# A change to a kernel

A Trainium2 kernel in Tile. Each change is traced through the code before it is run; then its result is given, and at the end why.

## The inputs

From the reference program:

~~~python
D_MODEL = 1024
BATCH = 1
SEQ = 1024
DEPTH = 1
N_META = 16
CHUNK = 128
RET_HEADS = 4
RET_DK = 128
RET_DV = 128
DSA_HEADS = 8
DSA_DH = 64
IDX_HEADS = 8
IDX_DH = 64
TOPK_MAX = 256
D_FF = 4 * D_MODEL
N_BUCKETS = 32
MAX_DISTANCE = 128
ROPE_BASE = 10000.0
EPS = 1e-6
NEG = -1e30
RET_W = RET_HEADS * RET_DV
DSA_W = DSA_HEADS * DSA_DH
D_MIX = RET_W + DSA_W
COL_SIZES = (RET_HEADS * RET_DK, RET_HEADS * RET_DK, RET_W, RET_W,
             DSA_W, DSA_DH, DSA_DH, IDX_HEADS * IDX_DH, IDX_DH, IDX_HEADS)
D_IN = sum(COL_SIZES)
SPLIT_POINTS = tuple(int(v) for v in np.cumsum(COL_SIZES)[:-1])
kernel_name = "hymba_retention_dsa_hybrid"
_drawn_inputs = setup_inputs
def setup_inputs(seed: int = 0) -> dict:
    key = jax.random.key(seed)
    ks = jax.random.split(key, 12)
    f32 = jnp.float32
    nrm = lambda k, s: jax.random.normal(k, s, dtype=f32)
    return {
        "x": nrm(ks[0], (BATCH, SEQ, D_MODEL)),
        "meta_tokens": nrm(ks[1], (N_META, D_MODEL)),
        "norm1_w": 1.0 + 0.02 * nrm(ks[2], (DEPTH, D_MODEL)),
        "w_in": nrm(ks[3], (DEPTH, D_MODEL, D_IN)) * D_MODEL ** -0.5,
        "ret_norm_w": 1.0 + 0.02 * nrm(ks[4], (DEPTH, RET_W)),
        "q_norm_w": 1.0 + 0.02 * nrm(ks[5], (DEPTH, DSA_DH)),
        "k_norm_w": 1.0 + 0.02 * nrm(ks[6], (DEPTH, DSA_DH)),
        "rel_bias": 0.5 * nrm(ks[7], (N_BUCKETS, DSA_HEADS)),
        "w_out": nrm(ks[8], (DEPTH, D_MIX, D_MODEL)) * D_MIX ** -0.5,
        "norm2_w": 1.0 + 0.02 * nrm(ks[9], (DEPTH, D_MODEL)),
        "w_ff1": nrm(ks[10], (DEPTH, D_MODEL, D_FF)) * D_MODEL ** -0.5,
        "w_ff2": nrm(ks[11], (DEPTH, D_FF, D_MODEL)) * D_FF ** -0.5,
    }
def setup_inputs(seed=0):
    import zlib
    import numpy as np
    out = dict(_drawn_inputs(seed))
    spreads = {}
    factors = {'norm1_w': 2.797, 'ret_norm_w': 6.895, 'q_norm_w': 8.0, 'k_norm_w': 8.0, 'norm2_w': 3.298}
    for name, (base, spread) in spreads.items():
        noise = np.random.default_rng([zlib.crc32(name.encode()), seed]).standard_normal(out[name].shape)
        drawn = base * np.exp(spread * noise) if base else spread * noise
        out[name] = __import__('jax').numpy.asarray(drawn.astype(out[name].dtype))
    for name, factor in factors.items():
        out[name] = (out[name] * factor).astype(out[name].dtype)
    return out
~~~

## The kernel

This version passes the check below. Parts that the changes do not touch are left out, as marked.

~~~python
from contextlib import ExitStack
import numpy as np
import concourse.bass as bass
import concourse.tile as tile
from concourse import mybir
from concourse._compat import with_exitstack
F32 = mybir.dt.float32
F32R = mybir.dt.float32r
BF = mybir.dt.bfloat16
I32 = mybir.dt.int32
AF = mybir.ActivationFunctionType
ALU = mybir.AluOpType
PSUM = bass.MemoryType.PSUM
DRAM = bass.MemoryType.DRAM
D = 1024
T = 1024
NM = 16
NB = 8
NK = NM + T
FF = 4096
NF = FF // 128
EPS = 1e-6
BIG = 1e30
TOPK = 256
# ... lines 25 to 30 stand in the diff
    inv = (np.float32(10000.0) ** (-np.arange(64, dtype=np.float32) / np.float32(64))).astype(np.float32)
    ang = (pos[:, None] * inv[None, :]).astype(np.float64)
    cos = np.zeros((128, 9, 64), np.float32)
    sin = np.zeros((128, 9, 64), np.float32)
    for b in range(9):
        a = ang[NM + 128 * b:NM + 128 * b + 128] if b < 8 else ang[:NM]
        cos[:len(a), b] = np.cos(a)
        sin[:len(a), b] = np.sin(a)
    lg = np.log(1.0 - 2.0 ** (-5.0 - np.arange(4)))
    i = np.arange(128)
    sc = 128.0 ** -0.5
    dec = np.zeros((128, 4, 128), np.float32)
    vec = np.zeros((128, 3, 4), np.float32)
    for h in range(4):
        dec[:, h] = np.exp(-lg[h] * 128.0) * (i[None, :] >= i[:, None])
        vec[:, 0, h] = np.exp(lg[h] * (i + 1.0))
        vec[:, 1, h] = np.exp(lg[h] * (127.0 - i)) * sc
        vec[:NM, 2, h] = np.exp(lg[h] * (15.0 - i[:NM])) * sc
    gam = [float(np.exp(lg[h] * 128)) for h in range(4)]
    L = WIN + 127
# ... lines 51 to 57 left out
    ident = np.eye(128, dtype=np.float32)
    pack = np.concatenate([a.reshape(128, -1) for a in (cos, sin, dec, vec)], axis=1)
    return ident, np.ascontiguousarray(pack), hot, gam
def chunks(n, c0=0):
    k = -(-n // 512)
    out = []
    for j in range(k):
        a, b = (n * j // k) // 2 * 2, (n * (j + 1) // k) // 2 * 2
        out.append((c0 + a, b - a))
    return out
@with_exitstack
def layer(ctx, tc, x, meta, norm1_w, w_in, ret_w, q_w, k_w, rel, w_out, norm2_w, w1, w2,
          ident_d, pack_d, hot_d, out, gam, dbg=None):
    nc = tc.nc
    dbg = dbg or (lambda name, ap: None)
    const = ctx.enter_context(tc.tile_pool(name="const", bufs=1))
    wp = ctx.enter_context(tc.tile_pool(name="wp", bufs=1))
    small = ctx.enter_context(tc.tile_pool(name="small", bufs=2))
# ... lines 76 to 81 left out
    big = stage.enter_context(tc.tile_pool(name="p1", bufs=1))
    pp = ctx.enter_context(tc.tile_pool(name="pp", bufs=2, space=PSUM))
    dr = ctx.enter_context(tc.tile_pool(name="dr", bufs=1, space=DRAM))
    def psA():
        return pp.tile([128, 512], F32, tag="A", name="psA", bufs=3)
    def psB():
        return pp.tile([128, 512], F32, tag="R", name="psB", bufs=5)
    psC = psD = psB
    p2 = {}
    def page(shape, dt, name):
        return pg.tile(shape, dt, tag="pg", name=name, bufs=8)
    def page_b(shape, dt, name):
        return p2["p"].tile(shape, dt, tag="pgb", name=name, bufs=4)
    def u_page(name):
        return page([128, 4, 512], F32R, name)
    nrows = [3]
    def row(name, shape=(128, D)):
        return big.tile(list(shape), F32, tag="row", name=name, bufs=nrows[0])
    def bcast(src, n):
        return bass.AP(tensor=src.tensor, offset=src.offset, ap=[[0, 128], [1, n]])
    ident = const.tile([128, 128], F32, name="ident")
    nc.sync.dma_start(ident, ident_d)
    nrow = const.tile([128, D], F32, name="nrow", tag="nrow")
    nc.sync.dma_start(nrow, bcast(norm1_w, D))
# ... lines 106 to 111 left out
    def rsqrt(ms, k, f=1.0, P=128):
        y = small.tile([128, k], F32, name="rs_y", tag=f"rsy{k}", bufs=6)
        nc.gpsimd.tensor_tensor(y[:P], ms, epst[f][:P, :k], op=ALU.add)
        nc.gpsimd.tensor_tensor(y[:P], y[:P], nhalf[:P, :k], op=ALU.pow)
        return y
    def norm_T(src, P, dst, u=None):
        ss = small.tile([128, 1], F32, name="ss")
        if u is None:
            u = row("u")
        nc.scalar.activation(u[:P, :D], src, AF.Square, scale=D ** -0.5, accum_out=ss[:P])
        r = rsqrt(ss[:P], 1, 1.0, P)
        nc.vector.scalar_tensor_tensor(u[:P, :D], src, r[:P], nrow[:P], op0=ALU.mult, op1=ALU.mult)
        for dg in range(2):
            tp = psB().rearrange("p (a b) -> p a b", a=4)
            for a in range(4):
                d = 4 * dg + a
                nc.tensor.transpose(tp[:, a, :P], u[:P, 128 * d:128 * d + 128], ident[:P, :P])
            hi, lo = dst(dg)
            nc.scalar.activation(hi, tp[:, :, :P], AF.Copy)
            nc.vector.tensor_tensor(lo, tp[:, :, :P], hi.bitcast(F32), op=ALU.subtract)
# ... lines 132 to 134 left out
    for b in (1, 2):
        xin[b] = px.tile([128, D], F32, tag="iq", name="xt", bufs=2)
    uth, utl = [], []
    for t in range(2):
        uth.append([u_page(f"uh{t}{g}") for g in range(2)])
        utl.append([u_page(f"ul{t}{g}") for g in range(2)])
    jk = big.tile([128, 128], BF, name="jk")
    jk_top = big.tile([128, NK], BF, name="jk_top")
    jk_cnt = big.tile([128, NM + 640], BF, name="jk_cnt")
    umh = const.tile([128, 8, NM], F32R, name="umh")
    uml = const.tile([128, 8, NM], F32R, name="uml")
    def load_x(b):
        xt = xin.get(b)
        if xt is None:
            xt = row("xt")
        nc.sync.dma_start(xt[:, :D], x[128 * b:128 * b + 128, :])
# ... lines 151 to 158 stand in the diff
        if alt:
            altc[0] += 1
        (nc.vector if alt and altc[0] % 2 else nc.gpsimd).tensor_tensor(shl, raw, shp.bitcast(F32), op=ALU.subtract)
        return hi, lo
    def load_cols(src, slices, d0=0, nd=8, alt=False):
        n = sum(w for _, w in slices)
        hs, ls = [], []
        for d in range(d0, d0 + nd, 2):
            raw = wp.tile([128, 2, n], F32, tag="wr", name="wr", bufs=3)
            w = slices[0][1]
            step = slices[1][0] - slices[0][0] if len(slices) > 1 else 0
            if len(slices) > 2:
                for j in range(2):
                    a = bass.AP(tensor=src.tensor, offset=src[128 * (d + j):, slices[0][0]:].offset,
                                ap=[[src.shape[1], 128], [step, len(slices)], [1, w]])
                    nc.sync.dma_start(raw[:, j].rearrange("p (s w) -> p s w", w=w), a)
            else:
                c = 0
                for s, w in slices:
                    nc.sync.dma_start(raw[:, :, c:c + w],
                                      src[128 * d:128 * d + 256, s:s + w].rearrange("(j p) w -> p j w", p=128))
                    c += w
            for j in range(2):
                h, l = split(raw[:, j], n, alt)
                hs.append(h)
                ls.append(l)
# ... lines 185 to 190 left out
    def proj(ps, b, hs, ls, c0, n):
        P = NM if b == 8 else 128
        for d in range(8):
            uh, ul = u_sl(b, d)
            wh, wl = hs[d][:, c0:c0 + n], ls[d][:, c0:c0 + n]
            nc.tensor.matmul(ps[:P, :n], uh, wh, start=d == 0, stop=False)
            nc.tensor.matmul(ps[:P, :n], ul, wh, start=False, stop=False)
            nc.tensor.matmul(ps[:P, :n], uh, wl, start=False, stop=d == 7)
    def do_norm1(b):
        if b == 8:
            xm = row("xt")
            nc.sync.dma_start(xm[:NM, :D], meta)
            norm_T(xm[:NM, :D], NM, lambda g: (umh[:, 4 * g:4 * g + 4, :], uml[:, 4 * g:4 * g + 4, :]))
        else:
            o = 128 * (b % 4)
            xt = load_x(b)
            norm_T(xt[:, :D], 128, lambda g: (uth[b // 4][g][:, :, o:o + 128], utl[b // 4][g][:, :, o:o + 128]))
    NS = 200
    kn = kp_.tile([128, 9, 64], F32, name="kn")
    vv = kp_.tile([128, 9, 128], F32R, name="vv")
    absw = const.tile([128, NB, 8], F32, name="absw")
    sgnw = const.tile([128, NB, 8], F32, name="sgnw")
    w8 = const.tile([128, NB, 8], F32, name="w8")
    kss = const.tile([128, 9], F32, name="kss")
    nc.vector.memset(kss, 1.0)
    def small_proj(b, hs, ls):
        P = NM if b == 8 else 128
        ps = psA()
        proj(ps, b, hs, ls, 0, NS)
        s = big.tile([128, NS], F32, name="smp", tag="smp", bufs=3)
        nc.scalar.activation(s[:P], ps[:P, :NS], AF.Copy)
        jk64 = jk[:, :64]
        nc.scalar.activation(jk64[:P], s[:P, 72:136], AF.Square, scale=0.125, accum_out=kss[:P, b:b + 1])
        nc.vector.tensor_copy(kn[:P, b], s[:P, 72:136])
        nc.scalar.activation(vv[:P, b, 0:64], s[:P, 136:200], AF.Copy)
        nc.vector.tensor_tensor(vv[:P, b, 64:128], s[:P, 136:200], vv[:P, b, 0:64].bitcast(F32), op=ALU.subtract)
        if b < 8:
            nc.vector.tensor_scalar(w8[:, b], s[:, 64:72], 8.0 ** -0.5, None, op0=ALU.mult)
            nc.vector.scalar_tensor_tensor(absw[:, b], w8[:, b], -1.0, w8[:, b], op0=ALU.mult, op1=ALU.max)
            nc.scalar.activation(sgnw[:, b], w8[:, b], AF.Sign)
        return s
    def stacks(tp, n, k0, hi, lo, sign):
        k = slice(k0, k0 + n)
        for a in (slice(0, 64), slice(64, 128)):
            nc.scalar.activation(hi[a, k], tp[0:64, :n], AF.Copy, scale=sign)
        for a in (slice(0, 64), slice(64, 128)):
            nc.vector.scalar_tensor_tensor(lo[a, k], tp[0:64, :n], sign, hi[0:64, k].bitcast(F32),
                                           op0=ALU.mult, op1=ALU.subtract)
    def key_T(srcs, k0, hi, lo, sign=1.0):
        tp = psB()
        n = 0
        for s, P in srcs:
            nc.tensor.transpose(tp[0:64, n:n + P], s, ident[:P, :P])
            n += P
        stacks(tp, n, k0, hi, lo, sign)
    ncol = [NM + 128 * (i + 1) for i in range(NB)]
    sc = [None] * NB
    def sc_tile(i, shape, dt, name):
        return kp_.tile(shape, dt, tag=f"sc{i}", name=name)
    def load_small():
        sh, sl = [], []
        lo8 = big.tile([128, 8, NS], F32R, tag="pk", name="wsl")
        for g in range(4):
            raw = wp.tile([128, 2, NS], F32, tag="wr", name="wrs", bufs=3)
            for c, w0, w in ((0, IK, 72), (72, DK, 128)):
                nc.sync.dma_start(raw[:, :, c:c + w], w_in[256 * g:256 * g + 256, w0:w0 + w].rearrange("(j p) w -> p j w", p=128))
            for j in range(2):
                hi = big.tile([128, NS], F32R, tag=("t1", "t2", "ro", "qkT")[g], name="wsh", bufs=2)
                lo = lo8[:, 2 * g + j]
                nc.scalar.activation(hi, raw[:, j], AF.Copy)
                (nc.vector if j else nc.gpsimd).tensor_tensor(lo, raw[:, j], hi.bitcast(F32), op=ALU.subtract)
                sh.append(hi)
                sl.append(lo)
        return sh, sl
    def index_q(b):
        ps = psA()
        proj(ps, b, ih, il, 0, 512)
        nat = wp.tile([128, 512], F32, tag="rl", name="nat", bufs=2)
        nc.scalar.activation(nat, ps, AF.Copy, scale=0.125)
        tp = psB()
        for c in range(4):
            nc.tensor.transpose(tp[:, 128 * c:128 * c + 128], nat[:, 128 * c:128 * c + 128], ident)
# ... lines 273 to 280 left out
    def index(i, st):
        sc[i] = sc_tile(i, [128, ncol[i]], F32, "sc")
        for h in range(8):
            for c0, w in chunks(ncol[i]):
                dst = sc[i][:, c0:c0 + w]
                ps = psC()
                nc.tensor.matmul(ps[:, :w], st[:, h], ikh[:, c0:c0 + w], start=True, stop=False)
                nc.tensor.matmul(ps[:, :w], st[:, h], ikl[:, c0:c0 + w], start=False, stop=True)
                r = big.tile([128, 512], F32, tag="oh", name="rl", bufs=3)
                nc.scalar.activation(r[:, :w], ps[:, :w], AF.Relu, scale=absw[:, i, h:h + 1])
                if h == 0:
                    nc.vector.tensor_scalar(dst, r[:, :w], sgnw[:, i, h:h + 1], None, op0=ALU.mult)
                else:
                    nc.vector.scalar_tensor_tensor(dst, r[:, :w], sgnw[:, i, h:h + 1], dst, op0=ALU.mult, op1=ALU.add)
        diag = sc[i][:, ncol[i] - 128:]
        nc.gpsimd.affine_select(diag, diag, pattern=[[-1, 128]], compare_op=ALU.is_ge, fill=-BIG,
                                base=0, channel_multiplier=1)
    do_norm1(0)
    L = hot_d.shape[1]
    hot = wp.tile([32, L], F32, tag="rl", name="hot", bufs=2)
# ... lines 301 to 303 left out
    g1 = dr.tile([8, L], F32, name="g1")
    gd = dr.tile([128, 8, L], F32, name="gd")
    ps = psA()
    nc.tensor.matmul(ps[:8, :L], relt, hot, start=True, stop=True)
    gt = wp.tile([8, L], F32, tag="rl", name="gt", bufs=2)
# ... lines 309 to 350 left out
    for b in range(9):
        P = NM if b == 8 else 128
# ... lines 353 to 361 left out
    def rotate(ps, P, b, nqk, name):
        src = ps[:P, 0:128 * nqk].rearrange("p (q s c) -> p q s c", q=nqk, s=2)
# ... lines 364 to 374 left out
        ps = psA()
# ... lines 376 to 384 left out
    def ret_in(h, c):
        hs, ls = st["w", h]
        q = c % 4
        if q == 0:
            st["ss", h] = small.tile([128, 4], F32, name="ssr")
            st["oh", h] = big.tile([128, 4, 128], F32, name="oh", tag="oh", bufs=3)
            st["fg", h] = big.tile([128, 4, 128], F32, name="fg", tag="fg", bufs=2)
        ps = psA()
# ... lines 393 to 402 left out
    def ret_out(h, c, ro, vz, ssr, oh, fg):
        q = c % 4
        S = st["S", h]
        tp = psB()
# ... lines 407 to 416 left out
        p2 = psD()
# ... lines 418 to 424 left out
        nc.scalar.activation(jk, oh[:, q], AF.Square, scale=2.0 * 128.0 ** -0.5, accum_out=ssr[:, q:q + 1])
        if q == 3:
            r = rsqrt(ssr, 4, 4.0)
            for j in range(4):
                nc.vector.scalar_tensor_tensor(oh[:, j], oh[:, j], r[:, j:j + 1], fg[:, j], op0=ALU.mult, op1=ALU.mult)
            nc.sync.dma_start(yrd[:, c - 3:c + 1, 128 * h:128 * h + 128], oh)
            dbg(f"yr{h}{c // 4}", oh.rearrange("p a b -> p (a b)"))
    hs, ls = load_cols(w_in, [(DQ, 512)], alt=True)
    for b in range(NB):
        ps = psA()
        proj(ps, b, hs, ls, 0, 512)
        p3 = ps.rearrange("p (h c) -> p h c", h=8)
        sq = wp.tile([128, 8, 64], F32, tag="rl", name="sq", bufs=2)
        nc.scalar.activation(sq, p3, AF.Square)
        ssq = small.tile([128, 8], F32, name="ssq")
        nc.vector.tensor_reduce(ssq, sq, axis=mybir.AxisListType.X, op=ALU.add)
        r = rsqrt(ssq, 8, 64.0)
        qn = wp.tile([128, 8, 64], F32, tag="rl", name="qn", bufs=2)
        nc.vector.tensor_tensor(qn, p3, r[:, :, None].to_broadcast([128, 8, 64]), op=ALU.mult)
        nc.gpsimd.tensor_tensor(qn, qn, qgain[:, None, :].to_broadcast([128, 8, 64]), op=ALU.mult)
# ... lines 445 to 447 left out
    wins = {i: min(ncol[i], WIN) for i in range(NB)}
    for i in range(NB):
        n = ncol[i]
        win = wins[i]
        segs[i] = [(c0, w, False) for c0, w in chunks(n - win)] + [(n - win, win, True)]
    qst = {}
    at = {}
    kc = [0]
    def open_att():
        at["q"] = page([128, 2, 8, 128], F32R, "qs")
        at["m"] = page([128, 2, 4, WIN], F32, "mb")
    def load_q(i):
        qr = wp.tile([128, 512], F32, tag="rl", name="qr", bufs=2)
        nc.sync.dma_start(qr, qd[:, i])
        tp = psA()
        for c in range(4):
            nc.tensor.transpose(tp[:, 128 * c:128 * c + 128], qr[:, 128 * c:128 * c + 128], ident)
        qst[i] = at["q"][:, i % 2]
        t4 = tp.rearrange("p (c n) -> p c n", c=4)
        q4 = qst[i].rearrange("p (c e) n -> p c e n", e=2)
        for e in range(2):
            a, z = (slice(0, 64), slice(64, 128)) if e == 0 else (slice(64, 128), slice(0, 64))
            nc.scalar.activation(q4[a, :, e], t4[a], AF.Copy)
            nc.vector.tensor_tensor(q4[z, :, e], t4[a], q4[a, :, e].bitcast(F32), op=ALU.subtract)
    def attend_p(i, g):
        n = ncol[i]
        win = wins[i]
        mb = at["m"][:, g]
        u = 2 * i + g
        nc.gpsimd.tensor_tensor(mb[:, :, :win], bias[:, 4 * g:4 * g + 4, WIN - win:],
                                sc[i][:, None, n - win:].to_broadcast([128, 4, win]), op=ALU.add)
        P = []
        sums = small.tile([128, 4], F32, name="sums")
        rs = small.tile([128, 4], F32, name="rs")
        for hh in range(4):
            per = 4 if i < 3 else 2
            if hh % per == 0:
                pp2 = (page if u < 4 or u % 4 >= 2 and i >= 3 else page_b)([128, per, NK if i >= 3 else n], F32, "P")
            p = pp2[:, hh % per]
            mn = small.tile([128, len(segs[i])], F32, name="mn", tag=f"mn{len(segs[i])}")
            for k, (c0, w, last) in enumerate(segs[i]):
                ps = psA()
                nc.tensor.matmul(ps[:, :w], qst[i][:, 4 * g + hh, :], knh[:, c0:c0 + w], start=True, stop=False)
                nc.tensor.matmul(ps[:, :w], qst[i][:, 4 * g + hh, :], knl[:, c0:c0 + w], start=False, stop=True)
                nc.vector.tensor_tensor_reduce(
                    out=p[:, c0:c0 + w], in0=ps[:, :w], in1=mb[:, hh, :win] if last else sc[i][:, c0:c0 + w],
                    scale=1.0, scalar=3e38, op0=ALU.add, op1=ALU.min, accum_out=mn[:, k:k + 1])
            m1 = mn
            if len(segs[i]) > 1:
                m1 = small.tile([128, 1], F32, name="m1")
                nc.vector.tensor_reduce(m1, mn, axis=mybir.AxisListType.X, op=ALU.min)
            nc.scalar.activation(p[:, :n], p[:, :n], AF.Exp, scale=-1.0, bias=m1, accum_out=sums[:, hh:hh + 1])
            P.append(p)
            yield
# ... lines 502 to 504 left out
    def attend_v(i, g):
        P, rs = res.pop((i, g))
        if g == 0:
            ydsa[i] = p2["p"].tile([128, 4, 128], F32, tag="yd", name="yd", bufs=4) if i else ap_.tile([128, 4, 128], F32, name="yd0")
        y = ydsa[i]
        pv = psD()
        tiles = [(8, 0, NM)] + [(b, NM + 128 * b, 128) for b in range(i + 1)]
        for k, (b, k0, kp) in enumerate(tiles):
            tp = psB()
            for hh in range(4):
                nc.tensor.transpose(tp[:kp, 128 * hh:128 * hh + 128], P[hh][:, k0:k0 + kp], ident)
            if "h" not in at:
                at["h"] = [page([128, 4, 512], F32R, "ph")]
            kc[0] += 1
            e = kc[0] % 2
            ph, pl = at["h"][e // 2][:, e % 2], at["h"][e // 2][:, 2 + e % 2]
            nc.scalar.activation(ph[:kp], tp[:kp], AF.Copy)
            nc.vector.tensor_tensor(pl[:kp], tp[:kp], ph[:kp].bitcast(F32), op=ALU.subtract)
            nc.tensor.matmul(pv, vv[:kp, b, :], ph[:kp], start=k == 0, stop=False)
            nc.tensor.matmul(pv, vv[:kp, b, :], pl[:kp], start=False, stop=k == len(tiles) - 1)
            yield
        rb = psB()
        for hh in range(4):
            nc.tensor.transpose(rb[:, 128 * hh:128 * hh + 128], rs[:, hh:hh + 1].to_broadcast([128, 128]), ident)
        r4 = rb.rearrange("p (c e n) -> p c e n", c=2, e=2)
        p4 = pv.rearrange("p (c e n) -> p c e n", c=2, e=2)
        tmp = small.tile([128, 2, 128], F32, name="ytmp", tag="ytmp", bufs=1)
        for e in range(2):
            a, z = (slice(0, 64), slice(64, 128)) if e == 0 else (slice(64, 128), slice(0, 64))
            nc.scalar.activation(tmp[a], p4[z, :, e], AF.Copy)
            nc.vector.tensor_tensor(tmp[a], p4[a, :, e], tmp[a], op=ALU.add)
            nc.vector.tensor_tensor(y[a, 2 * g:2 * g + 2], r4[a, :, e], tmp[a], op=ALU.mult)
        if g == 1:
            dbg(f"yd{i}", y.rearrange("p a b -> p (a b)"))
    nrow = const.tile([128, D], F32, name="nrow2", tag="nrow")
# ... lines 540 to 568 stand in the diff
    def out_mm(ch, b, ys, hp):
# ... lines 570 to 599 stand in the diff
            e = min(live, key=lambda v: v[0])
            try:
                next(e[2])
                e[0] += 1.0 / e[1]
            except StopIteration:
                live.remove(e)
    prev = None
    for h in range(4):
        st["w", h] = load_cols(w_in, [(o + 128 * h, 128) for o in (RQ, RK, RV, RG)])
        ret_meta(h)
        for c in range(NB):
            if h == 3 and c == 5:
                open_att()
                load_q(0)
            if h == 3 and c == 6:
                load_q(1)
            if h == 3 and c == 7:
                spread((4, attend_p(0, 0)))
# ... lines 618 to 622 left out
    spread((4, attend_p(0, 1)))
    def count_ge(g, cand, cnt, jk_):
        for j, i in enumerate(g):
            nc.vector.tensor_scalar(jk_[:, :ncol[i]], sc[i], cand[:, j:j + 1], 0.0, op0=ALU.is_ge, op1=ALU.add,
                                    accum_out=cnt[:, j:j + 1])
    def count_sign(g, cand, cnt):
        for j, i in enumerate(g):
            nc.scalar.activation(jk_top[:, :ncol[i]], sc[i], AF.Sign, scale=-1.0, bias=cand[:, j:j + 1],
                                 accum_out=cnt[:, j:j + 1])
    def topk(g, on_act):
        k = len(g)
        def st(name, dt, bufs=2):
            return small.tile([128, k], dt, name=name, tag=f"{name}{g[0]}", bufs=bufs)
# ... lines 636 to 641 left out
        nc.vector.tensor_scalar(t0, cnt, TOPK - 0.5, -1.0, op0=ALU.is_ge, op1=ALU.add)
        step = st("tstep", I32, 1)
        if on_act:
            nc.vector.tensor_scalar(step, t0, 2.0, 1.0, op0=ALU.mult, op1=ALU.add)
        cand = st("tcand", I32)
        nc.vector.tensor_scalar(cand, t0, 1 << 30, None, op0=ALU.bitwise_xor)
        for bit in range(30, -1, -1):
            cnt = st("tcnt", F32)
            tt = st("tt", I32)
            if on_act:
                count_sign(g, cand.bitcast(F32), cnt)
                for j, i in enumerate(g):
                    nc.vector.tensor_scalar(tt[:, j:j + 1], cnt[:, j:j + 1], ncol[i] - 2.0 * TOPK + 1.5, float(1 << bit),
                                            op0=ALU.is_gt, op1=ALU.mult)
            else:
                count_ge(g, cand.bitcast(F32), cnt, jk_)
                nc.vector.tensor_scalar(tt, cnt, TOPK - 0.5, float(1 << bit), op0=ALU.is_lt, op1=ALU.mult)
            yield
# ... lines 660 to 665 left out
        if on_act:
            up1 = st("tcand", I32)
            nc.gpsimd.tensor_tensor(up1, cand, step, op=ALU.add)
# ... lines 669 to 671 left out
            nc.vector.scalar_tensor_tensor(tt, cnt, TOPK - 0.5, step, op0=ALU.is_ge, op1=ALU.mult)
            fin = st("tfin", I32, 1)
            nc.gpsimd.tensor_tensor(fin, cand, tt, op=ALU.add)
            cand = fin
        thr = cand.bitcast(F32)
        for j, i in enumerate(g):
            n = ncol[i]
            Tj = thr[:, j:j + 1]
            need = small.tile([128, 1], F32, name="need")
            nc.vector.tensor_scalar(jk_[:, :n], sc[i], Tj, 0.0, op0=ALU.is_gt, op1=ALU.add, accum_out=need)
            nc.vector.tensor_scalar(need, need, -1.0, float(TOPK), op0=ALU.mult, op1=ALU.add)
            eq = big.tile([128, NK], BF, tag="eq", name="eq", bufs=1)
            nc.vector.tensor_scalar(eq[:, :n], sc[i], Tj, None, op0=ALU.is_equal)
            cum = row("cum", (128, NK))
            nc.vector.tensor_tensor_scan(cum[:, :n], eq[:, :n], eq[:, :n], 0.0, op0=ALU.add, op1=ALU.max)
            nc.vector.scalar_tensor_tensor(eq[:, :n], cum[:, :n], need, eq[:, :n], op0=ALU.is_le, op1=ALU.mult)
            nc.vector.scalar_tensor_tensor(eq[:, :n], sc[i], Tj, eq[:, :n], op0=ALU.is_gt, op1=ALU.add)
            nc.vector.tensor_scalar(sc[i], eq[:, :n], -BIG, BIG, op0=ALU.mult, op1=ALU.add)
            diag = sc[i][:, n - 128:]
            nc.gpsimd.affine_select(diag, diag, pattern=[[-1, 128]], compare_op=ALU.is_ge, fill=BIG,
# ... lines 692 to 697 left out
            except StopIteration:
                runs.remove(g)
    dbg("mk7", sc[7])
    dbg("mk1", sc[1])
    stage.close()
    p2["p"] = ctx.enter_context(tc.tile_pool(name="p2", bufs=1))
    pieces = {4: [(0, 0)], 5: [(0, 1)], 7: [(0, 2)], 9: [(0, 3)], 10: [(1, 0)], 11: [(1, 1)], 12: [(1, 2)],
              13: [(1, 3)], 14: [(1, 4)], 15: [(1, 5)]}
    for u in range(2, 2 * NB):
        i, g = u // 2, u % 2
        if g == 0 and i + 1 < NB:
            load_q(i + 1)
        work = [(4, attend_p(i, g))]
        if u == 2:
            work.append((2, attend_v(0, 0)))
        work.append(((u - 1) // 2 + 2, attend_v((u - 1) // 2, (u - 1) % 2)))
# ... lines 714 to 796 stand in the diff
        if k == 1:
# ... lines 798 to 822 stand in the diff
    arrays, args = {}, []
    def add(name, a):
        arrays[name] = a
        args.append(nc.dram_tensor(name, a.shape, mybir.dt.from_np(a.dtype), kind="ExternalInput").ap())
    for name in _INS:
        a = np.ascontiguousarray(inputs[name])
        if name in ("x", "w_in", "w_out", "w_ff1", "w_ff2"):
            a = a[0]
        add(f"in_{name}_dram", a)
    ident, pack, hot, gam = shape_constants()
    add("ident_dram", ident)
    add("pack_dram", pack)
    add("hot_dram", hot)
    args.append(nc.dram_tensor("out_0_dram", (T, D), F32, kind="ExternalOutput").ap())
    with tile.TileContext(nc, schedule_with_timeline_sim=True) as tc:
        layer(tc, *args, gam, dbg=dbg(nc, tc) if dbg else None)
    return arrays
def kernel(**inputs):
# ... lines 841 to 845 left out
    return r.results[0]["out_0_dram"].reshape(1, T, D)
~~~

## The check

Each version is built for the chip and then run in the instruction-level simulator with its race detector on. The run must end, and the outputs must be finite and agree with the reference within bounds. A version can fail by a data race, a semaphore race, a deadlock, NaN or inf, wrong values, a read of memory that it has not written, or a refusal by the build. The simulator fills memory that was never written with NaN and refuses most reads of bytes that still belong to an earlier tile. Tile gives a tile its slot at its first write; tiles of one tag take their slots in the order in which the code first writes them, while other ready work may be reordered; a deadlock over slots is found when the kernel is built.

## Change 1, to the kernel above

~~~diff
--- before.py
+++ after.py
@@ -25,6 +25,7 @@
 RQ, RK, RV, RG, DQ, DK, DV, IQ, IK, IW = 0, 512, 1024, 1536, 2048, 2560, 2624, 2688, 3200, 3264
 WIN = 240
 WB = 9
+E1S, E1L, E2AS, E2AL, E2BS, E2BL = "p", "pv", "v", "v", "p", "vvp"
 SCRATCH = 1024
 def shape_constants():
     pos = np.arange(NK, dtype=np.float32)
@@ -151,8 +152,7 @@
         return xt
     altc = [0]
     def split(raw, n, alt=False):
-        hi = wp.tile([128, n], F32R, tag="wh", name="wh", bufs=WB)
-        lo = wp.tile([128, n], F32R, tag="wl", name="wl", bufs=WB)
+        hi, lo = [wp.tile([128, n], F32R, tag=f"w{k}", name=f"w{k}", bufs=WB) for k in "hl"]
         shp = hi if len(raw.shape) == 2 else hi.rearrange("p (a b) -> p a b", a=raw.shape[1])
         shl = lo if len(raw.shape) == 2 else lo.rearrange("p (a b) -> p a b", a=raw.shape[1])
         nc.scalar.activation(shp, raw, AF.Copy)
@@ -540,29 +540,26 @@
     nc.sync.dma_start(nrow, bcast(norm2_w, D))
     hd = dr.tile([128, NB, D], F32, name="hd")
     ow = {}
-    acc = {}
-    def acc_sl(b, ch):
-        if (b, ch) in acc:
-            return acc[b][:, 512 * ch:512 * ch + 512]
-        return None
+    hrow = []
     oc = [0]
     def out_prep(ch, b):
         yr = wp.tile([128, 512], F32, tag="rl", name="yr", bufs=2)
         nc.sync.dma_start(yr, yrd[:, b])
-        hp = acc_sl(b, ch)
-        if hp is None:
-            hp = p2["p"].tile([128, 512], F32, tag="hp", name="hp", bufs=2)
+        if "y" not in at:
+            at["y"] = [[p2["p"].tile([128, 512], F32R, tag="aop", name="ys", bufs=6) for _ in range(4)],
+                       page([128, 4, 512], F32R, "ys")]
+            at["y"][1] = [at["y"][1][:, k] for k in range(4)]
+            at["hp"] = [p2["p"].tile([128, 512], F32, tag="aop", name="hp", bufs=6) for _ in range(2)]
+        oc[0] += 1
+        hp = at["hp"][oc[0] % 2]
         nc.sync.dma_start(hp, x[128 * b:128 * b + 128, 512 * ch:512 * ch + 512])
         tp = psB()
         for c in range(4):
             nc.tensor.transpose(tp[:, 128 * c:128 * c + 128], yr[:, 128 * c:128 * c + 128], ident)
-        if "y" not in at:
-            at["y"] = [p2["p"].tile([128, 4, 512], F32R, name="ys"), page([128, 4, 512], F32R, "ys")]
-        oc[0] += 1
-        ys = at["y"][oc[0] % 2].rearrange("p k (c n) -> p k c n", c=4)
+        ys = [a.rearrange("p (c n) -> p c n", c=4) for a in at["y"][oc[0] % 2]]
         for k, src in enumerate((tp.rearrange("p (c n) -> p c n", c=4), ydsa[b])):
-            nc.scalar.activation(ys[:, k], src, AF.Copy)
-            (nc.gpsimd if k else nc.vector).tensor_tensor(ys[:, 2 + k], src, ys[:, k].bitcast(F32), op=ALU.subtract)
+            nc.scalar.activation(ys[k], src, AF.Copy)
+            (nc.gpsimd if k else nc.vector).tensor_tensor(ys[2 + k], src, ys[k].bitcast(F32), op=ALU.subtract)
         return ys, hp
     def out_w(ch, alt=False):
         ow[0] = load_cols(w_out, [(512 * ch, 512)], alt=alt)
@@ -570,30 +567,20 @@
         hs, ls = ow[0]
         ps = psB()
         for d in range(8):
-            yh, yl = ys[:, d // 4, d % 4], ys[:, 2 + d // 4, d % 4]
+            yh, yl = ys[d // 4][:, d % 4], ys[2 + d // 4][:, d % 4]
             nc.tensor.matmul(ps, yh, hs[d], start=d == 0, stop=False)
             nc.tensor.matmul(ps, yl, hs[d], start=False, stop=False)
             nc.tensor.matmul(ps, yh, ls[d], start=False, stop=d == 7)
             yield
-        nc.vector.tensor_tensor(hp, ps, hp, op=ALU.add)
-        if acc_sl(b, ch) is None:
-            nc.sync.dma_start(hd[:, b, 512 * ch:512 * ch + 512], hp)
+        dst = hrow[0][:, b % 2, :512] if b >= 4 and ch == 0 else hp
+        nc.vector.tensor_tensor(dst, ps, hp, op=ALU.add)
+        nc.sync.dma_start(hd[:, b, 512 * ch:512 * ch + 512], dst)
     def out_piece(ch, b):
         if b == 0:
             out_w(ch, ch == 0)
         pre = out_prep(ch, b)
         yield
         yield from out_mm(ch, b, *pre)
-    def norm2_a(b):
-        if "n" not in at:
-            at["n"] = [page([128, 2, D], F32, "nr") for _ in range(2)]
-        nr = at["n"][b % 2]
-        nc.sync.dma_start(nr[:, 0], hd[:, b])
-        norm2(b, nr[:, 0], nr[:, 1])
-    def norm2(b, src, u=None):
-        s = slice(128 * (b % 4), 128 * (b % 4) + 128)
-        norm_T(src, 128, lambda g: (u2h[b // 4][g][:, :, s], u2l[b // 4][g][:, :, s]), u)
-    units = [(i, g) for i in range(NB) for g in range(2)]
     def spread(*gens):
         live = [[0.5 / n, n, g] for n, g in gens]
         while live:
@@ -714,83 +701,70 @@
         for ch, b in pieces.get(u, ()):
             work.append((9, out_piece(ch, b)))
         spread(*work)
+    G = 2
+    NP = NF // G
+    ADD, SUB = ALU.add, ALU.subtract
+    U = {m: [page_b([128, 4, 512], F32R, f"u{m}{k}") for k in "hl"] for m in (2, 4)}
+    f1 = [page([128, 4, 4, 128], F32, "f1") for _ in range(2)]
+    def norm2(b, src, u):
+        ss = small.tile([128, 1], F32, name="ss")
+        nc.scalar.activation(u, src, AF.Square, scale=D ** -0.5, accum_out=ss)
+        r = rsqrt(ss, 1)
+        nc.vector.scalar_tensor_tensor(u, src, r, nrow, op0=ALU.mult, op1=ALU.mult)
+        s = slice(128 * (b % 4), 128 * (b % 4) + 128)
+        tps = []
+        for dg in range(2):
+            tp = psB().rearrange("p (a b) -> p a b", a=4)
+            for a in range(4):
+                d = 4 * dg + a
+                nc.tensor.transpose(tp[:, a], u[:, 128 * d:128 * d + 128], ident)
+            tps.append(tp)
+        def halves(m, x, eng):
+            h, l = [v[:, :, s] for v in U[m]]
+            nc.scalar.activation(h, x, AF.Copy)
+            eng.tensor_tensor(l, x, h.bitcast(F32), op=SUB)
+        def temp(tag="rl"):
+            if tag == "rl":
+                return wp.tile([128, 4, 128], F32, tag="rl", name="ut", bufs=2)
+            return p2["p"].tile([128, 4, 128], F32, tag="yd", name="ut", bufs=4)
+        def total(m, x, y, op, eng):
+            t = temp()
+            nc.vector.tensor_tensor(t, x, y, op=op)
+            halves(m, t, eng)
+        g1, g2 = f1[0][:, b % 4], f1[1][:, b % 4]
+        if b < 4:
+            nc.scalar.activation(g1, tps[0], AF.Copy)
+            halves(2, tps[0], nc.vector)
+            nc.scalar.activation(g2, tps[1], AF.Copy)
+            total(4, tps[1], g1, SUB, nc.gpsimd)
+        else:
+            t = temp("yd")
+            nc.scalar.activation(t, tps[0], AF.Copy)
+            total(3, t, tps[1], SUB, nc.gpsimd)
+            halves(5, tps[1], nc.vector)
+            total(6, tps[0], g1, ADD, nc.gpsimd)
+            total(7, tps[1], g2, ADD, nc.vector)
     def norms_a():
+        nr = [page([128, 2, D], F32, "nr") for _ in range(2)]
         for b in range(4):
-            norm2_a(b)
+            nc.sync.dma_start(nr[b % 2][:, 0], hd[:, b])
+            norm2(b, nr[b % 2][:, 0], nr[b % 2][:, 1])
             yield
-    u2h = [[page_b([128, 4, 512], F32R, f"vh0{g}") for g in range(2)], None]
-    u2l = [[page_b([128, 4, 512], F32R, f"vl0{g}") for g in range(2)], None]
     spread((NB + 1, attend_v(NB - 1, 1)), (9, out_piece(1, 6)), (5, norms_a()))
     att.close()
     keep.close()
-    G = 2
     big = ctx.enter_context(tc.tile_pool(name="p3", bufs=1, side="right"))
-    nrows[0] = 2
-    for b in (4, 5, 6, 7, 0, 1, 2, 3):
-        if b % 2 == 0:
-            pair = page([128, 2, D], F32, "acc")
-        acc[b] = pair[:, b % 2]
-    for b in (4, 5, 6):
-        nc.sync.dma_start(acc[b][:, 512:], hd[:, b, 512:])
-    for b in range(4, 8):
-        acc[b, 0] = True
-    acc[7, 1] = True
-    u2h[1] = [u_page(f"vh1{g}") for g in range(2)]
-    u2l[1] = [u_page(f"vl1{g}") for g in range(2)]
-    hbuf = {k: [big.tile([128, T], F32R, name=f"{k}{j}") for j in range(4)] for k in ("hh", "hl")}
-    def ff1_w(g, alt=False):
-        hl = {}
-        for dg in range(2):
-            raw = wp.tile([128, 4, 128 * G], F32, tag="wr", name="wr1", bufs=3)
-            nc.sync.dma_start(raw, w1[512 * dg:512 * dg + 512, 128 * G * g:128 * G * (g + 1)].rearrange("(a p) f -> p a f", p=128))
-            for f in range(G):
-                hl[f, dg] = split(raw[:, :, 128 * f:128 * f + 128], 512, alt)
-        return hl
-    def ff1_t(g, hl, t):
-        for f in range(G):
-            n = (G * g + f) % 4
-            hh, hl_ = hbuf["hh"][n], hbuf["hl"][n]
-            ps = psA()
-            for d in range(8):
-                wh, wl = hl[f, d // 4]
-                a = slice(128 * (d % 4), 128 * (d % 4) + 128)
-                rh, rl = u2h[t][d // 4][:, d % 4, :], u2l[t][d // 4][:, d % 4, :]
-                nc.tensor.matmul(ps, wh[:, a], rh, start=d == 0, stop=False)
-                nc.tensor.matmul(ps, wl[:, a], rh, start=False, stop=False)
-                nc.tensor.matmul(ps, wh[:, a], rl, start=False, stop=d == 7)
-                yield
-            s = slice(512 * t, 512 * t + 512)
-            r = wp.tile([128, 512], F32, tag="rl", name="rf", bufs=2)
-            nc.scalar.activation(r, ps, AF.Relu)
-            nc.vector.scalar_tensor_tensor(r, ps, 0.0, r, op0=ALU.max, op1=ALU.mult)
-            nc.scalar.activation(hh[:, s], r, AF.Copy)
-            nc.gpsimd.tensor_tensor(hl_[:, s], r, hh[:, s].bitcast(F32), op=ALU.subtract)
-    def ff1(g):
-        hl = ff1_w(g)
-        for t in range(2):
-            spread((16, ff1_t(g, hl, t)))
-        return [(hbuf["hh"][(G * g + f) % 4], hbuf["hl"][(G * g + f) % 4]) for f in range(G)]
-    def ff2(g, hid):
-        ws = []
-        for f in range(G):
-            raw = wp.tile([128, D], F32, tag="wr", name="wr2", bufs=3)
-            r0 = 128 * (G * g + f)
-            nc.sync.dma_start(raw, w2[r0:r0 + 128, :])
-            ws.append([split(raw[:, 512 * ch:512 * ch + 512], 512) for ch in range(2)])
-        for b in range(NB):
-            s = slice(128 * b, 128 * b + 128)
-            for ch in range(2):
-                ps = psC() if ch else psD()
-                for f in range(G):
-                    hh, hl_ = hid[f]
-                    wh, wl = ws[f][ch]
-                    nc.tensor.matmul(ps, hh[:, s], wh, start=f == 0, stop=False)
-                    nc.tensor.matmul(ps, hl_[:, s], wh, start=False, stop=False)
-                    nc.tensor.matmul(ps, hh[:, s], wl, start=False, stop=f == G - 1)
-                dst = acc[b][:, 512 * ch:512 * ch + 512]
-                nc.vector.tensor_tensor(dst, ps, dst, op=ALU.add)
-            if g == NF // G - 1:
-                nc.sync.dma_start(out[s, :], acc[b])
+    def page_c(shape, dt, name):
+        return big.tile(shape, dt, tag="pgc", name=name, bufs=5)
+    hrow.append(page_c([128, 2, D], F32, "hrow"))
+    def load_h(b):
+        nc.sync.dma_start(hrow[0][:, b % 2, 512:], hd[:, b, 512:])
+    for m, pg_ in ((5, page), (3, page), (6, page_c), (7, page_c)):
+        U[m] = [pg_([128, 4, 512], F32R, f"u{m}{k}") for k in "hl"]
+    def norm2_b(b):
+        norm2(b, hrow[0][:, b % 2], wp.tile([128, D], F32, tag="wr", name="un", bufs=3))
+        if b < 6:
+            load_h(b + 2)
     todo = [(1, 7), (0, 4), (0, 5), (0, 6), (0, 7)]
     pre = out_prep(*todo[0])
     for k, (ch, b) in enumerate(todo):
@@ -798,25 +772,197 @@
             out_w(0, True)
         nxt = out_prep(*todo[k + 1]) if k < 4 else None
         spread((8, out_mm(ch, b, *pre)))
+        if k == 0:
+            load_h(4)
+            load_h(5)
         pre = nxt
-        if k == 2:
-            norm2(4, acc[4])
-    def norms():
-        for b in range(5, 8):
-            norm2(b, acc[b])
-            yield
-    w0 = ff1_w(0, True)
-    spread((16, ff1_t(0, w0, 0)), (3, norms()))
+        if k >= 2:
+            norm2_b(k + 2)
+    W1 = {2: ("b1", "b2", ADD), 4: ("b2",), 3: ("a1",), 5: ("a1", "a2", ADD), 6: ("b1", "a1", SUB), 7: ("a2", "b2", SUB),
+          1: ("a1", "b2", ADD)}
+    EVAC = {2: [("1b", 1), ("2b", -1)], 4: [("1b", "+"), ("1a", 1)], 3: [("2a", 1), ("2b", "+")], 5: [("2a", "+"), ("1a", "-")],
+            6: [("2b", "+")], 7: [("1a", "+")], 1: [("1a", "+"), ("2b", "+")]}
+    FIN = {("1b", 4), ("2a", 5), ("1a", 1), ("2b", 1)}
+    ORD = (2, 4, 3, 5, 6, 7, 1)
+    groups = [(1, ORD[:2]), (0, ORD), (1, ORD[2:])] + [(p, ORD) for p in range(2, NP)]
+    units = [(gi, p, m) for gi, (p, ms) in enumerate(groups) for m in ms]
+    hid = {q: dr.tile([128, NP, 512], F32, name=f"hid{q}") for q in ("1a", "1b", "2a", "2b")}
+    raws = {}
+    def w1_load(gi, dg):
+        if gi >= len(groups):
+            return
+        p = groups[gi][0]
+        raw = wp.tile([128, 4, 128 * G], F32, tag="wr", name="wr1", bufs=3)
+        nc.sync.dma_start(raw, w1[512 * dg:512 * dg + 512, 128 * G * p:128 * G * (p + 1)].rearrange("(a p) f -> p a f", p=128))
+        raws[gi, dg] = raw
+    ec = [0]
+    def eng(pattern):
+        ec[0] += 1
+        return nc.gpsimd if pattern[ec[0] % len(pattern)] == "p" else nc.vector
+    def operand(srcs, op, e1, e2):
+        hi, lo = [wp.tile([128, 512], F32R, tag=f"w{k}", name=f"w{k}", bufs=WB) for k in "hl"]
+        s = srcs[0]
+        view = (lambda v: v) if len(s.shape) == 2 else (lambda v: v.rearrange("p (a b) -> p a b", a=s.shape[1]))
+        if len(srcs) == 2:
+            s = view(wp.tile([128, 512], F32, tag="rl", name="sum", bufs=2))
+            e1.tensor_tensor(s, *srcs, op=op)
+        nc.scalar.activation(view(hi), s, AF.Copy)
+        e2.tensor_tensor(view(lo), s, view(hi).bitcast(F32), op=SUB)
+        return hi, lo
+    wops = {}
+    def prep1(n):
+        if n >= len(units):
+            return
+        gi, p, m = units[n]
+        if n == 0:
+            w1_load(0, 0)
+            w1_load(0, 1)
+        if n == 0 or units[n - 1][0] != gi:
+            w1_load(gi + 1, 0)
+        spec = W1[m]
+        srcs = [raws[gi, int(k[1]) - 1][:, :, 128 * "ab".index(k[0]):128 * "ab".index(k[0]) + 128] for k in spec[:2]]
+        wops[n] = operand(srcs, spec[2] if len(spec) > 2 else None, eng(E1S), eng(E1L))
+        if n + 1 == len(units) or units[n + 1][0] != gi:
+            w1_load(gi + 1, 1)
+    C = {}
+    AHEAD1 = 4
+    def unit1(n):
+        gi, p, m = units[n]
+        prep1(n + AHEAD1)
+        hi, lo = wops.pop(n)
+        ps = psA() if n % 2 else psB()
+        uh, ul = U[m]
+        for d in range(4):
+            a = slice(128 * d, 128 * d + 128)
+            nc.tensor.matmul(ps, hi[:, a], uh[:, d], start=d == 0, stop=False)
+            nc.tensor.matmul(ps, lo[:, a], uh[:, d], start=False, stop=False)
+            nc.tensor.matmul(ps, hi[:, a], ul[:, d], start=False, stop=d == 3)
+        for q, how in EVAC[m]:
+            if how in (1, -1):
+                tag, k = ("yd", 4) if q in ("1a", "2b") else ("aop", 6)
+                C[p, q] = p2["p"].tile([128, 512], F32, tag=tag, name="c" + q, bufs=k)
+                nc.scalar.activation(C[p, q], ps, AF.Copy, scale=float(how))
+            else:
+                c = C[p, q]
+                nc.vector.tensor_tensor(c, c, ps, op=ADD if how == "+" else SUB)
+                if (q, m) in FIN:
+                    nc.scalar.activation(c, c, AF.Relu)
+                    nc.scalar.activation(c, c, AF.Square)
+                    nc.sync.dma_start(hid[q][:, p], C.pop((p, q)))
+    NO = 4
+    NQ = NP // NO
+    grp = {}
+    def load_g(o, q):
+        if o >= NQ:
+            return
+        pg_ = {"1a": page, "a2": page, "a1": page_b, "2a": page_b}.get(q, page_c)
+        t = pg_([128, NO, 512], F32, "g" + q)
+        if q in hid:
+            nc.sync.dma_start(t, hid[q][:, NO * o:NO * o + NO])
+        else:
+            c0 = 512 * (int(q[1]) - 1)
+            r0 = 128 * G * NO * o
+            nc.sync.dma_start(t, w2[r0:r0 + 128 * G * NO, c0:c0 + 512]
+                              .rearrange("(j i p) n -> i p j n", i=G, p=128)["ab".index(q[0])])
+        grp[o, q] = t
+    STAGES = [(3, ("1a",), ("a2", "b2", SUB)),
+              (6, ("2a", "1a", SUB), ("a1", "a2", ADD)),
+              (5, ("1a", "1b", ADD), ("b2",)),
+              (7, ("1b", "2b", SUB), ("b1", "b2", ADD)),
+              (1, ("1a", "2b", ADD), ("a1", "b2", ADD)),
+              (4, ("2b",), ("b1", "a1", SUB)),
+              (2, ("2a", "2b", ADD), ("a1",))]
+    NS_ = len(STAGES)
+    AFTER = {1: ("a2", "a1", "2a"), 3: ("1b",), 4: ("b2", "1a"), 5: ("b1",), 6: ("2b",)}
+    fops = {}
+    AHEAD2 = 3
+    def prep2(n):
+        if n >= NQ * NS_ * NO or n in fops:
+            return
+        o, s, j = n // (NS_ * NO), n // NO % NS_, n % NO
+        m, a, b = STAGES[s]
+        def get(spec, es, el):
+            return operand([grp[o, k][:, j] for k in spec[:2]], spec[2] if len(spec) > 2 else None, eng(es), eng(el))
+        fops[n] = get(a, E2AS, E2AL), get(b, E2BS, E2BL)
+        if j == NO - 1:
+            for q in AFTER.get(s, ()):
+                load_g(o + 1, q)
+    M = {}
+    def combine(k, j, op):
+        for tb in range(4):
+            eng("pv").tensor_tensor(M[k][:, tb], M[k][:, tb], M[j][:, tb], op=op)
+    def store(k, t, n, tb):
+        r0 = 512 * (t - 1) + 128 * tb
+        nc.sync.dma_start(out[r0:r0 + 128, 512 * (n - 1):512 * n], M[k][:, tb])
+    COMBOS = {0: [(6, 2, SUB)], 1: [(6, 3, ADD)], 2: [(3, 5, ADD)], 3: [(7, 5, SUB)], 4: [(7, 1, ADD), (6, 1, ADD)],
+              5: [(7, 4, ADD), (2, 4, ADD)]}
+    def stage2(o, s):
+        m = STAGES[s][0]
+        n0 = (o * NS_ + s) * NO
+        last = o == NQ - 1 and s == NS_ - 1
+        ps = [psA() if s % 2 == 0 and tb < 3 else psB() for tb in range(4)]
+        steps = [(tb, j) for tb in range(4) for j in range(NO)] if last else [(tb, j) for j in range(NO) for tb in range(4)]
+        if last:
+            for j in range(NO):
+                prep2(n0 + j)
+        for tb, j in steps:
+            if tb == 0:
+                prep2(n0 + j + AHEAD2)
+            (ah, al), (bh, bl) = fops[n0 + j]
+            t = slice(128 * tb, 128 * tb + 128)
+            nc.tensor.matmul(ps[tb], ah[:, t], bh, start=j == 0, stop=False)
+            nc.tensor.matmul(ps[tb], al[:, t], bh, start=False, stop=False)
+            nc.tensor.matmul(ps[tb], ah[:, t], bl, start=False, stop=j == NO - 1)
+            if j == NO - 1:
+                dst = M[m][:, tb]
+                if last:
+                    nc.vector.tensor_tensor(M[6][:, tb], M[6][:, tb], ps[tb], op=SUB)
+                    store(6, 2, 2, tb)
+                if o == 0 and m in (1, 2, 3):
+                    nc.scalar.activation(dst, ps[tb], AF.Copy)
+                else:
+                    nc.vector.tensor_tensor(dst, ps[tb], dst, op=ADD)
+                if last:
+                    store(2, 2, 1, tb)
+        if o == NQ - 1:
+            for c in COMBOS.get(s, ()):
+                combine(*c)
+            if s in (2, 5):
+                for tb in range(4):
+                    store(*((3, 1, 2) if s == 2 else (7, 1, 1)), tb)
+    for n in range(AHEAD1):
+        prep1(n)
+    norm2_b(7)
+    U[1] = [page([128, 4, 512], F32R, f"u1{k}") for k in "hl"]
+    for n in range(4):
+        unit1(n)
     for b in range(4):
-        nc.sync.dma_start(acc[b], hd[:, b])
-    for b in range(NB):
-        dbg(f"h{b}", acc[b])
-    spread((16, ff1_t(0, w0, 1)))
-    hid = [(hbuf["hh"][f], hbuf["hl"][f]) for f in range(G)]
-    for g in range(NF // G):
-        nxt = ff1(g + 1) if g + 1 < NF // G else None
-        ff2(g, hid)
-        hid = nxt
+        s = slice(128 * b, 128 * b + 128)
+        t = wp.tile([128, 4, 128], F32, tag="rl", name="ut", bufs=2)
+        nc.gpsimd.tensor_tensor(t, f1[0][:, b], U[5][0][:, :, s].bitcast(F32), op=ADD)
+        nc.gpsimd.tensor_tensor(t, t, U[5][1][:, :, s].bitcast(F32), op=ADD)
+        nc.scalar.activation(U[1][0][:, :, s], t, AF.Copy)
+        nc.gpsimd.tensor_tensor(U[1][1][:, :, s], t, U[1][0][:, :, s].bitcast(F32), op=SUB)
+    for n in range(4, len(units)):
+        unit1(n)
+        if n == len(units) - 30:
+            for q in ("1a", "a2", "b2"):
+                load_g(0, q)
+    for m in (3, 6, 5, 7, 1, 4):
+        M[m] = page([128, 4, 512], F32, f"m{m}")
+    for q in ("2a", "a1", "1b", "b1", "2b"):
+        load_g(0, q)
+    M[2] = page_c([128, 4, 512], F32, "m2")
+    for m, b, ch in ((6, 4, 1), (5, 0, 1), (7, 0, 0), (4, 4, 0)):
+        nc.sync.dma_start(M[m], hd[:, b:b + 4, 512 * ch:512 * ch + 512])
+    for n in range(AHEAD2):
+        prep2(n)
+    for tb in range(4):
+        nc.gpsimd.tensor_tensor(M[7][:, tb], M[7][:, tb], M[4][:, tb], op=SUB)
+        nc.gpsimd.tensor_tensor(M[7][:, tb], M[7][:, tb], M[5][:, tb], op=ADD)
+    for o in range(NQ):
+        for s in range(NS_):
+            stage2(o, s)
 _INS = ["x", "meta_tokens", "norm1_w", "w_in", "ret_norm_w", "q_norm_w", "k_norm_w", "rel_bias", "w_out",
         "norm2_w", "w_ff1", "w_ff2"]
 def build(nc, inputs, dbg=None):
~~~

### Trace

**Step 1. Hunks in order.**
- New engine-pattern strings (`E1S` to `E2BL`).
- `split` builds `hi, lo` in a comprehension, tags `wh`/`wl`, `bufs=WB`.
- `out_prep`: `ys` and `hp` move to tag `aop` (6 slots) plus one `pg` page; `acc` goes.
- `out_mm` writes to `hp` or `hrow`, then always stores to `hd`.
- `norm2` is rewritten: it fills `U[2..7]` and `f1`, with temporaries on `rl` (2 slots), `yd` (4) and `un` on `wr` (3).
- The `todo` loop gains `load_h` and `norm2_b`.
- The FFN becomes seven-product block multiplication: `prep1`/`unit1` into DRAM `hid`, then `prep2`/`stage2` into `M` and `out`.

**Step 2. `split`.** The tags are still `"wh"` and `"wl"`, and `hi` comes first. Nothing differs.

**Step 3. `out_prep` and `aop`.** Four `ys` tiles and two `hp` tiles fill six slots and are made once. `oc[0] % 2` alternates both sets, so Tile's access history orders a refill behind the last read. The later users, `c1b` and `c2a`, come after the last `out_mm`.

**Step 4. Does `hrow` get overwritten before it is read?** (0,4) writes row 0 at k=1 and (0,5) row 1 at k=2; then `norm2_b(4)` reads row 0 and `load_h(6)` refills its right half. k=3 writes (0,6) and runs `norm2_b(5)`; k=4 writes (0,7) and runs `norm2_b(6)`; `norm2_b(7)` follows the loop. The right halves in `hd` for b=4, 5, 6 come from earlier pieces and b=7 from k=0. Each half has a writer before its read.

**Step 5. First-product algebra.** With rows of B as d-halves and columns as token halves: U2=B11, U4=B21−B11, U3=B12−B22, U5=B22, U6=B12+B11, U7=B22+B21, U1=B11+B22. `W1` supplies b1+b2, b2, a1, a1+a2, b1−a1, a2−b2, a1+b2. `EVAC` gives 1a = M4−M5+M7+M1, 2a = M3+M5, 1b = M2+M4, 2b = −M2+M3+M6+M1. These are the Strassen sums, and `FIN` names the last contribution of each.

**Step 6. Second-product algebra.** The seven `STAGES` pairs match too. M7 is seeded H11−H21+H12, so M1+M4−M5+M7 ends with H11 only. M6 loses the old M2 at s=0 and the last `ps` at the end, so it holds M1−M2+M3+M6+H22. `store` gives rows 512(t−1)+128tb. The values agree.

**Step 7. Operand legality.** `halves` and `total` read PSUM on VectorE or ScalarE only; the `nc.gpsimd` calls receive `t`, which is SBUF. In `total` only one input is in PSUM. The Trainium skill's PSUM page bars GpSimd from PSUM and VectorE from two PSUM tensor inputs; neither occurs.

**Step 8. `wr` slots around `norm2_b(7)`.** `for n in range(AHEAD1): prep1(n)` runs n=0..3 first. The units are n0=(p1,m2), n1=(p1,m4) in group 0; n2..n8 = p0 with m = 2,4,3,5,6,7,1 in group 1; group 2 starts at n9.
- `prep1(0)`: `w1_load(0,0)`, `w1_load(0,1)`, `w1_load(1,0)`. Three slots are full.
- `prep1(1)`: after its operand, `w1_load(1,1)` takes the slot of (0,0), last read by n0.
- `prep1(2)`: `w1_load(gi + 1, 0)` loads (2,0) into the slot of (0,1), last read by n1.
- `prep1(3)`: no load.

The holders are now (1,0), (1,1) and (2,0). Then `norm2_b(7)` asks for `wp.tile([128, D], F32, tag="wr", name="un", bufs=3)`, a fourth tile. When does one of the three free?

**Step 9. Release of the holders.** (1,0) is read by a1/b1 of n2, n4, n5, n6 and n8. (1,1) is read by n2, n3, n5, n7 and n8. (2,0) is read only by n9 onwards. A release needs every reader, so `un` needs the operands of n5 through n8 to be formed. Those come later in the code, in `prep1(n + AHEAD1)` from `unit1(1)` to `unit1(4)`. Lateness alone is no cycle, since ready work may move ahead, so their needs are followed.

**Step 10. What operands n4 to n8 need.** For `wh`/`wl`, n0..n8 are nine tiles against `WB = 9`, so no cycle arises there. n4 has a single source and needs no `rl`. n5 has spec `("a1", "a2", ADD)` and does `s = view(wp.tile([128, 512], F32, tag="rl", name="sum", bufs=2))`, with its first write in `e1.tensor_tensor(s, *srcs, op=op)`. n6, n7 and n8 do the same.

**Step 11. `rl` order.** For b=7, `norm2` takes the `else` branch: `total(3..)`, `total(6..)` and `total(7..)` each call `temp()`, making three `rl` tiles. Their first writes read `tps`, which are transposes of `u`, and `u` is `un`. In code order these three precede the `sum` tiles of n5 to n8, and tiles of one tag are first written in code order. So the n5 sum waits for the `ut` tiles, these wait for `un`, `un` waits for a `wr` release, and every possible release waits for n5 or something later. The cycle closes whatever the engine timing.

**Step 12. Can any branch escape it?** The `wr` order puts (2,0) before `un`, so `un` cannot take a slot ahead of it. (2,0) itself needs only n1, so it does get its slot. The `un` tiles for b=4, 5, 6 precede the w1 loads and find load_cols tiles that `split` has already consumed. Only b=7 comes after the preloads. The cycle stands.

**Step 13. Remaining places.** `pgc` has five slots: `hrow` and U6/U7, later four `g` tiles and `M[2]`, which fits. `prep2` holds at most four steps of two operands, eight of nine `wh` slots. `p3` grows, but the pool totals are partly in left-out lines, so no sum is formed.

**Step 14. Weighing.** The arithmetic, the DRAM order and the operand rules hold. The circular wait of Steps 8 to 11 is independent of schedule and would be met at build time, before any value exists. The forecast is a slot deadlock at `un` in `norm2_b(7)`; the remaining doubt is whether the builder keeps the `rl` order as strictly as assumed.

Verdict before the run: it deadlocks (chance of passing: 9 in 100).

### Result

The version deadlocked.

~~~text
DeadlockException: Deadlock detected!
Tile gb2_9962 (needed by I-9963, InstDMACopy from kernel.py::865) is waiting for a slot of tag 'pgc' of pool 'p3' (bufs=5); all of that tag's slots are held by hrow_7617, u6h_7622, u6l_7623, u7h_7624, u7l_7625.
Tile un_7998 (needed by I-8000, InstActivation from kernel.py::711) is waiting for a slot of tag 'wr' of pool 'wp' (bufs=3); all of that tag's slots are held by wr1_7972, wr1_7984, wr1_7986.
If the tiles on a line above must be live at the same time, raise bufs= for their tag or give some of them another tag.
  line 990, in kernel: arrays = build(nc, inputs)
  line 983, in build: with tile.TileContext(nc, schedule_with_timeline_sim=True) as tc:
~~~

## Trying a fix

Steps 8 to 11 found this: `un_7998` is their b=7 `un`, and the three `wr1` holders are (1,0), (1,1) and (2,0). The `gb2_9962` line follows: `hrow_7617` waits for `norm2_b(7)`, the U6 and U7 tiles for the stalled units. The fix moves `norm2_b(7)` ahead of the preloads.

~~~diff
--- before.py
+++ after.py
@@ -931,7 +931,7 @@
                 for tb in range(4):
                     store(*((3, 1, 2) if s == 2 else (7, 1, 1)), tb)
+    norm2_b(7)
     for n in range(AHEAD1):
         prep1(n)
-    norm2_b(7)
     U[1] = [page([128, 4, 512], F32R, f"u1{k}") for k in "hl"]
     for n in range(4):
~~~

Now `un` finds `wr` slots whose weight tiles `split` has consumed, and its three `rl` temporaries precede every `sum`. Its release then serves the `wr1` loads. Afterwards `hrow` and U6/U7 free `pgc` for four `g` tiles and `M[2]`, five in all; `pg` peaks at eight and `yd` at four. No tile is added. The remaining risk is a space, race or accuracy fault hidden behind the deadlock. Chance of passing: 84 in 100.

The patched version passed the check.

The pass confirms that moving `norm2_b(7)` ahead of the preloads removes the cycle and that no second fault that the check finds stood behind it; the patched version was not run on a chip. One clause of the forecast is incomplete: "finds `wr` slots whose weight tiles `split` has consumed". The `un` tiles of b=4, 5 and 6 come between and use `wr` slots after those weight tiles, so the slot may have to be freed by one of those norms. The cure gives up `prep1(0)` to `prep1(3)` ahead of this norm.

## Why change 1 failed

Tiles of one tag take their slots in code order, and a slot frees only after its last reader. Here the readers that had to free `wr` stood behind the blocked norm in `rl`; that link comes from the code. Before the change, this norm's scratch was `row("u")`, a tag that no weight load used, and it took no `rl` tile, so weight loads ahead of it could not close such a cycle.

On a chip. The build stops while the instructions are being ordered, so no program exists and nothing reaches a chip.

The trace in hindsight. Steps 8 to 11 decided it: three `wr` holders, `un` as the fourth request, and the return path through the `rl` tiles. Recounted, the readers of the two group 1 tiles (units 2, 4, 5, 6, 8 and 2, 3, 5, 7, 8), the three `rl` tiles of b=7 and the unit numbering all hold. One remark is false: Step 13 says that `p3` grows, but the eight 4 KiB `hbuf` tiles and two 4 KiB `row` slots that it held before, 40 KiB per partition, give way to five 8 KiB `pgc` slots, again 40 KiB; the forecast does not rest on it. The doubt in Step 14 over how strictly `rl` order is kept is not settled by the message, which does not print the `rl` link; the deadlock at `un` and the pass of the patched version both agree with it. Step 13 counts five `pgc` uses correctly but does not foresee the message's `pgc` line, which went away with the same cycle. It leaves the pool totals open on left-out lines; the patched version built and passed, so they fit.

To carry over. When a change prefetches into a rotating tag ahead of another user of that tag, list the readers that must finish before each held slot frees, and check whether every one of those slots has a reader that must wait for the blocked user, be it for data or, as here, through the first-write order of another shared tag.
